# A change to a kernel

A Trainium2 kernel in raw Bass. Each change is traced through the code before it is run; then its result is given, and at the end why.

## The inputs

From the reference program:

~~~python
D_MODEL = 1024
BATCH = 1
SEQ = 256
DEPTH = 2
HEAD_DIM = 64
GROUP_HEADS = 4
GROUP_WIDTH = GROUP_HEADS * HEAD_DIM
N_GROUPS = 4
MIX_WIDTH = N_GROUPS * GROUP_WIDTH
ROPE_THETA = 10000.0
EPS = 1e-6
Q_BLOCK = 128
NEG = -1e30
MLA_Q_RANK = 192
MLA_KV_RANK = 128
MLA_NOPE = 64
MLA_ROPE = 32
MLA_V = 64
MLA_QK = MLA_NOPE + MLA_ROPE
SWA_KV_HEADS = 2
WINDOW = 128
MOBA_BLOCK = 256
MOBA_TOPK = 3
D_FF = 2816
CONV_WIDTH = 3
PLE_DIM = 256
SB_COLS = 3 * GROUP_WIDTH
MLA_COLS = MLA_Q_RANK + MLA_KV_RANK + MLA_ROPE
SWA_COLS = GROUP_WIDTH + 2 * SWA_KV_HEADS * HEAD_DIM
MOBA_COLS = 3 * GROUP_WIDTH
OFF_SB = 0
OFF_MLA = OFF_SB + SB_COLS
OFF_SWA = OFF_MLA + MLA_COLS
OFF_MOBA = OFF_SWA + SWA_COLS
N_IN = OFF_MOBA + MOBA_COLS
kernel_name = 'hybrid_parallel_head_groups_block'
_drawn_inputs = setup_inputs
def setup_inputs(seed: int = 0) -> dict:
    key = jax.random.key(seed)
    ks = jax.random.split(key, 32)
    f32 = jnp.float32
    def nrm(k, shape, fan_in):
        return jax.random.normal(k, shape, f32) * (fan_in ** -0.5)
    def gain(k, shape):
        return 1.0 + 0.05 * jax.random.normal(k, shape, f32)
    L = DEPTH
    return {
        'x': jax.random.normal(ks[0], (BATCH, SEQ, D_MODEL), f32),
        'p': jax.random.normal(ks[1], (DEPTH, BATCH, SEQ, PLE_DIM), f32),
        'positions': jnp.tile(jnp.arange(SEQ, dtype=jnp.int32)[None, :], (BATCH, 1)),
        'attn_norm': gain(ks[2], (L, D_MODEL)),
        'w_in': nrm(ks[3], (L, D_MODEL, N_IN), D_MODEL),
        'mla_q_norm': gain(ks[4], (L, MLA_Q_RANK)),
        'mla_w_uq': nrm(ks[5], (L, MLA_Q_RANK, GROUP_HEADS * MLA_QK), MLA_Q_RANK),
        'mla_kv_norm': gain(ks[6], (L, MLA_KV_RANK)),
        'mla_w_ukv': nrm(ks[7], (L, MLA_KV_RANK, GROUP_HEADS * (MLA_NOPE + MLA_V)), MLA_KV_RANK),
        'mla_q_gain': gain(ks[8], (L, MLA_QK)),
        'mla_k_gain': gain(ks[9], (L, MLA_QK)),
        'swa_q_gain': gain(ks[10], (L, HEAD_DIM)),
        'swa_k_gain': gain(ks[11], (L, HEAD_DIM)),
        'swa_sinks': 0.5 * jax.random.normal(ks[12], (L, GROUP_HEADS), f32),
        'moba_q_gain': gain(ks[13], (L, HEAD_DIM)),
        'moba_k_gain': gain(ks[14], (L, HEAD_DIM)),
        'group_norm': gain(ks[15], (L, MIX_WIDTH)),
        'w_o': nrm(ks[16], (L, MIX_WIDTH, D_MODEL), MIX_WIDTH * 2 * DEPTH),
        'ffn_norm': gain(ks[17], (L, D_MODEL)),
        'w_up': nrm(ks[18], (L, D_MODEL, 2 * D_FF), D_MODEL),
        'conv_w': nrm(ks[19], (L, CONV_WIDTH, 2 * D_FF), CONV_WIDTH),
        'conv_b': 0.01 * jax.random.normal(ks[20], (L, 2 * D_FF), f32),
        'w_down': nrm(ks[21], (L, D_FF, D_MODEL), D_FF * 2 * DEPTH),
        'ple_proj': nrm(ks[22], (L, PLE_DIM, D_MODEL), PLE_DIM * 2 * DEPTH),
        'ple_gate': nrm(ks[23], (L, D_MODEL, D_MODEL), D_MODEL),
    }
def setup_inputs(seed=0):
    import zlib
    import numpy as np
    out = dict(_drawn_inputs(seed))
    spreads = {}
    factors = {'mla_q_norm': 4.667,
     'mla_q_gain': 4.278,
     'mla_k_gain': 4.526,
     'swa_q_gain': 4.066,
     'swa_k_gain': 4.485,
     'swa_sinks': 64.0,
     'moba_q_gain': 4.8,
     'moba_k_gain': 4.567,
     'conv_b': 8.0}
    for name, (base, spread) in spreads.items():
        noise = np.random.default_rng([zlib.crc32(name.encode()), seed]).standard_normal(out[name].shape)
        drawn = base * np.exp(spread * noise) if base else spread * noise
        out[name] = __import__('jax').numpy.asarray(drawn.astype(out[name].dtype))
    for name, factor in factors.items():
        out[name] = (out[name] * factor).astype(out[name].dtype)
    return out
~~~

## The kernel

This version passes the check below. Parts that the changes do not touch are left out, as marked.

~~~python
from contextlib import ExitStack
import numpy as np
import concourse.bass as bass
from concourse import mybir
F32 = mybir.dt.float32
F32R = mybir.dt.float32r
BF16 = mybir.dt.bfloat16
I32 = mybir.dt.int32
ALU = mybir.AluOpType
ACT = mybir.ActivationFunctionType
AX = mybir.AxisListType
P = 128
D = 1024
SEQ = 256
DEPTH = 2
TT = SEQ // P
KT = D // P
H = 4
HD = 64
GW = H * HD
# ... lines 21 to 24 left out
NOPE, PE_DIM = 64, 32
QK = NOPE + PE_DIM
# ... lines 27 to 31 left out
OFF_MOBA = OFF_SWA + GW + 2 * 2 * HD
# ... lines 33 to 36 left out
S_MLAQ, S_MLAK = 256, 256 + QK
S_QN = S_MLAK + QK
# ... lines 39 to 77 left out
_at = [0]
def _cols(n):
    _at[0] += n
    return _at[0] - n
ST_X = _cols(8)
ST_L = _cols(8)
ST_PE = _cols(2)
ST_M = _cols(32)
ST_B = _cols(32)
ST_S = _cols(24)
RS_MLA, RS_MOBA, RS_SWA = _cols(8), _cols(8), _cols(8)
MX = _cols(8)
NB = _cols(8)
SNK = _cols(8)
DENS = [_cols(8) for _ in range(3)]
RDEN = _cols(8)
ST_G = _cols(16)
ST_ALL = _at[0]
GROUP_ORDER = [SB, MLA, MOBA, SWA]
PER_LAYER = {
    "x_squared": 8, "roots": 12, "hn_ready": 4, "xT_ready": 12, "hT_ready": 4, "diag_made": 1, "row_root": 1,
    "xT_high": 12, "xT_low": 12, "pr_ready": 6, "squared": 7, "sums_ready": 4, "ssk_ready": 1,
    "lat_done": 2, "lat_T": 2, "cT_ready": 2, "mla_up": 2, "mla_up_ready": 4, "v_ready": 6,
    "mla_qk": 2, "mla_T": 2, "mT_ready": 4, "rrow_ready": 1, "uq_zero": 1, "up_high": 2, "up_low": 2, "cT_low": 2, "proj_high": 2, "proj_low": 2, "mla_high": 1, "mla_low": 1, "sbq_high": 1, "sbq_low": 1, "moba_qk": 1,
    "moba_T": 2, "mobaT_ready": 6, "swa_qk": 1, "swa_T": 2, "swaT_ready": 6, "sbT_ready": 3,
    "scores_ready": 9, "softmax_bias": 9, "sink_arg": 3,
    "sink_exp": 1, "probs_ready": 24, "probs_T": 9, "pt_ready": 9, "pv_ready": 4,
    "group_out": 4, "group_sq": 8, "group_done": 4, "sb_z": 3, "sb_abs": 3, "sb_exp": 3,
    "sb_log": 3, "sb_soft": 3, "sp_high": 3, "sp_low": 3, "sb_minus": 3, "sb_probs": 3, "groups_T": 4, "mix_ready": 4, "mix_low": 4,
    "wo_done": 3, "x_mid": 4, "low_copied": 2 * STEPS, "halves_summed": 2 * STEPS, "tap2": 4 * STEPS, "tap1": 4 * STEPS, "conv_done": 4 * STEPS,
    "silu": STEPS, "prod": STEPS, "g_high": STEPS, "g_low": STEPS,
    "proj_done": 3, "pp_ready": 4, "down_done": 3, "x_mlp": 4, "gate_ready": 3, "sigmoid": 4, "ple_term": 4,
    "x_done": 4, "tables": 1, "sg_landed": 16, "uq_landed": 16, "uq2_landed": 16,
    "ukv_landed": 16, "conv_landed": 16, "p_landed": 16, "ng_landed": 16,
}
PAIRED = (0, 2, 1, 3)
GROUPED = (0, 1, 2, 3)
EVEN_ODD = ((slice(0, HD), slice(0, H, 2)), (slice(HD, P), slice(1, H, 2)))
LOW_HIGH = ((slice(0, HD), slice(0, 2)), (slice(HD, P), slice(2, H)))
PART_BANKS = (5, 4, 6)
PART_COLS = (slice(512, 1024), slice(0, 512), slice(1024, 1536))
PARTS = 3
AT_START, AT_MIDDLE, AT_GATE = (4, 5, 6, 7), (0, 1, 2, 3), (4, 5, 6, 7)
PROJ_BANKS = (4, 6, 5, 7)
def part_heads(order, part):
    if part == 1:
        return slice(0, H)
    heads = order[part:part + 2]
    return slice(H + heads[0], H + heads[1] + 1, heads[1] - heads[0])
def build(nc, x_in, p_cols, positions, w_in, w_uq, w_ukv, attn_cols, norm_gains,
          small_gains, w_o, w_up, conv_cols, w_down, ple_proj, ple_gate, out):
    with ExitStack() as ctx:
# ... lines 130 to 141 left out
        hT = sb("hT", [P, KT, SEQ])
        hT_hl = sb("hT_hl", [P, KT * 2 * SEQ + UP_AT], F32R)
        sb("hT_edge", [P, 256 - UP_AT])
        gT_h = sb("gT_h", [P, 2, 2, SEQ], F32R)
        gT_l = sb("gT_l", [P, 2, 2, SEQ], F32R)
        with nc.sbuf_tensor("pT_l", [P, 2, SEQ], F32R) as pT_l:
            pass
        pT = sb("pT", [P, 2, SEQ])
        pT_h = sb("pT_h", [P, 2, SEQ], F32R)
        ng = sb("ng", [P, 2 * D])
        gcol = sb("gcol", [P, DEPTH, KT])
        rrow = sb("rrow", [P, SEQ])
        sg = sb("sg", [P, S_ROW])
        with nc.sbuf_tensor("uq_l", [P, 2, H * QK], F32R) as uq_l:
            pass
        uq = sb("uq", [P, 2, H * QK])
        with nc.sbuf_tensor("ukv_l", [P, H * 2 * HD], F32R) as ukv_l:
            pass
        ukv = sb("ukv", [P, H * 2 * HD])
        ukv_h = sb("ukv_h", [P, H * 2 * HD], F32R)
        conv = sb("conv", [P, 4, 2 * FT])
        ident = sb("ident", [P, P])
        ident_b = sb("ident_b", [P, P], BF16)
        causal = sb("causal", [P, P], BF16)
        above = sb("above", [P, P], BF16)
# ... lines 167 to 170 left out
        inv_freq = sb("inv_freq", [P, HD // 2])
        pos_i = sb("pos_i", [P, TT], I32)
        pos_f = sb("pos_f", [P, TT])
        rope_c = sb("rope_c", [P, TT, HD])
        rope_s = sb("rope_s", [P, TT, HD])
        rope_c32 = sb("rope_c32", [P, TT, PE_DIM])
        rope_s32 = sb("rope_s32", [P, TT, PE_DIM])
        gc = sb("gc", [P, 4, TT, HD])
        gs = sb("gs", [P, 4, TT, HD])
        pr = sb("pr", [P, 2, TT, 512])
        kpe = sb("kpe", [P, TT, PE_DIM])
        with nc.sbuf_tensor("g_late", [P, 2, STEPS - EARLY, 2, SEQ], F32R) as g_late:
# ... lines 183 to 185 left out
        mT = sb("mT", [P, 2, H, SEQ])
        v_moba = sb("v_moba", [P, TT, GW])
        v_swa = sb("v_swa", [P, TT, 2 * HD])
        v_sb = sb("v_sb", [P, TT, GW])
        rot = sb("rot", [P, TT, 512])
        uq_h = sb("uq_h", [P, 2, H * QK], F32R)
        tmp = sb("tmp", [P, 1024])
        qk_moba = sb("qk_moba", [P, H + 2, SEQ])
        qk_swa = sb("qk_swa", [P, H + 1, SEQ])
        qk_sb = sb("qk_sb", [P, H + 2, SEQ])
# ... lines 196 to 203 left out
        ps = ctx.enter_context(nc.psum_tensor("ps", [P, 8, 512], F32))
        mk = hT[:].rearrange("p k n -> p (k n)")[:, 0:TT * H * QK].rearrange(
# ... lines 206 to 216 left out
        hT_all, hU_all = (hT_hl[:, a:a + KT * 2 * SEQ].rearrange("p (k a n) -> p k a n", k=KT, a=2)
# ... lines 218 to 229 left out
        low_halves = [a[:, H:H + 2, :] for a in (qk_sb, qk_moba)]
# ... lines 231 to 245 left out
        F = {name: sem(name) for name in PER_LAYER}
# ... lines 247 to 256 left out
        def quarter(i):
            t, half = divmod(i, 2)
            return t, slice(half * 512, (half + 1) * 512)
# ... lines 260 to 273 left out
        def _(sp):
            for t in range(TT):
                sp.dma_start(x[:, t, :], x_in[0, t * P:(t + 1) * P, :]).then_inc(x_landed[t], 16)
            for layer in range(DEPTH):
# ... lines 278 to 284 left out
                def rows(w, k, n):
# ... lines 286 to 290 left out
                for u, (c, w, k, n) in enumerate(WIN_PARTS):
                    load(rows(w_in, k, n)[:, :, c:c + w], u)
                    if layer == 0 and u == M_SB_K:
                        load_small(sp, 0)
                for n, (k, m) in enumerate(WO_ROWS):
                    load(rows(w_o, k, m), U_WO + n)
                load(rows(ple_proj, 0, 2), U_PROJ)
# ... lines 298 to 302 left out
                for s in range(STEPS):
                    load(rows(w_down, 2 * s, 2), U_DOWN + s)
                for n, (k, m) in enumerate(GATE_ROWS):
                    load(rows(ple_gate, k, m), U_GATE + n)
# ... lines 307 to 312 left out
        def _(pool):
            for t, v in ((neg_half, -0.5), (ident, 0.0), (causal, 0.0), (above, 0.0),
                         (neg_tri, -1.0), (neg_ones, -1.0)):
                pool.memset(t[:], v).then_inc(consts_made, 1)
            for j in range(HD // 2):
                freq = float(np.float32(ROPE_THETA ** (-2.0 * j / HD)))
# ... lines 319 to 321 left out
            for t, op, fill, sign in ((ident, ALU.not_equal, 1.0, 1), (causal, ALU.is_ge, NEG, 1),
                                      (above, ALU.is_gt, NEG, -1), (neg_tri, ALU.is_ge, 0.0, 1)):
# ... lines 324 to 327 left out
            pool.tensor_copy(ident_b[:], ident[:]).then_inc(consts_made, 1)
# ... lines 329 to 339 left out
            for layer in range(DEPTH):
# ... lines 341 to 362 left out
                def heads_root(a, kh, rs, n):
                    m = TT * (H + kh)
                    pool.wait_ge(F["sums_ready"], base["sums_ready"] + n)
                    chained(mean(a, m, HD))
                    chained(inverse_root(a, m))
                    r = stat(a + m, m).rearrange("p (t h) -> p t h", t=TT)
                    query_scale(rs, r[:, :, 0:H], HD)
                if layer == 0:
                    pool.memset(uq[QR - P:P, 1, :], 0.0).then_inc(consts_made, 1)
                    pool.wait_ge(consts_made, 13)
                    for z in (qk_sb, qk_moba, qk_swa):
# ... lines 374 to 381 left out
                def make_tables():
                    for i, c in enumerate((S_SWAQ, S_SWAK, S_MOBAQ, S_MOBAK)):
                        def gain(a, n):
                            return sg[:, a:a + n].unsqueeze(1).broadcast_to([P, TT, n])
                        for o, table, g in (
                                (gc[:, i], rope_c[:], gain(c, HD)),
# ... lines 388 to 403 left out
                chained(mean(ST_M, 16, QK))
                chained(inverse_root(ST_M, 16))
                query_scale(RS_MLA, stat(ST_M + 16, 8).rearrange("p (t h) -> p t h", t=TT), QK)
# ... lines 407 to 419 left out
        def _(act):
# ... lines 421 to 425 left out
            for layer in range(DEPTH):
# ... lines 427 to 441 left out
                def x_high(n, banks, quarters=range(4)):
                    for k in quarters:
                        t, half = divmod(k, 2)
                        c = slice(4 * half, 4 * half + 4), slice(t * P, (t + 1) * P)
# ... lines 446 to 466 left out
                def exps(g, rs, den, order=PAIRED, parts=range(PARTS)):
# ... lines 468 to 471 left out
                    for part in parts:
                        act.wait_ge(F["softmax_bias"], base["softmax_bias"] + PARTS * g + part + 1)
                        cols = range(ST_ALL)[part_heads(order, part)]
                        w = PART_COLS[part]
                        w = (w.stop - w.start) // len(cols)
                        for i, col in enumerate(cols):
# ... lines 478 to 547 left out
                for t in range(TT):
                    copied(mq[:, t].rearrange("p h n -> p (h n)"), ps[:, 4 + 2 * t, 0:H * QK],
# ... lines 550 to 553 left out
                act.activation(rot[:, :, 0:H * QK], mq.rearrange("p t h n -> p t (h n)"),
# ... lines 555 to 563 left out
                for b in range(3):
                    c = slice(b * 512, (b + 1) * 512)
                    act.wait_ge(F["sb_z"], base["sb_z"] + b + 1)
                    act.activation(sb_e[:, c], ps[:, 4 + b, :], ACT.Abs).then_inc(F["sb_abs"], 1)
                for b in range(3):
                    c = slice(b * 512, (b + 1) * 512)
# ... lines 570 to 572 left out
                for b in range(3):
                    c = slice(b * 512, (b + 1) * 512)
# ... lines 575 to 582 left out
                def mT_out(t):
                    for a in range(2):
                        copied(mT[0:QK, a, :, t * P:(t + 1) * P],
                               ps[0:QK, a, :].rearrange("p (k n) -> p k n", k=H),
# ... lines 587 to 596 left out
                for b in range(3):
                    c = slice(b * 512, (b + 1) * 512)
# ... lines 599 to 613 left out
                for t in range(TT):
                    for rows, heads in EVEN_ODD:
                        copied(qk_moba[rows, heads, t * P:(t + 1) * P],
                               ps[rows, t, 0:256].rearrange("p (k n) -> p k n", k=2),
                               "moba_T", 1 + t, "mobaT_ready")
                    copied(qk_moba[:, H:H + 2, t * P:(t + 1) * P],
# ... lines 620 to 625 left out
                for t in range(TT):
                    for rows, heads in LOW_HIGH:
                        copied(qk_swa[rows, heads, t * P:(t + 1) * P],
                               ps[rows, 2 + t, 0:256].rearrange("p (k n) -> p k n", k=2),
                               "swa_T", 1 + t, "swaT_ready")
                    copied(qk_swa[:, H, t * P:(t + 1) * P], ps[:, 2 + t, 256:384],
# ... lines 632 to 643 left out
                exps(2, RS_SWA, DENS[2], GROUPED)
                act.wait_ge(F["sink_arg"], base["sink_arg"] + PARTS)
# ... lines 646 to 664 left out
                def low_half(s, half):
                    bank = 4 * (1 - s % 2) + 2 * half
                    unit_done(act, layer, unit_up(s, half))
                    act.activation(low_halves[half], ps[:, bank:bank + 2, SEQ:2 * SEQ], ACT.Copy
                                   ).then_inc(F["low_copied"], 1)
                def taps(s, half):
                    par, bank = s % 2, 4 * (1 - s % 2) + 2 * half
                    act.wait_ge(F["halves_summed"], base["halves_summed"] + 2 * s + half + 1)
                    for j in range(2):
                        f = s * 2 + half * FT + j
                        act.activation(cv[par][:, 2 * half + j, :], ps[:, bank + j, 0:SEQ],
# ... lines 676 to 723 left out
        def _(pe):
            pe.sem_inc(w_used, RING)
            pe.wait_ge(consts_made, 12)
            for layer in range(DEPTH):
# ... lines 728 to 737 left out
                def split_product(dst, a_h, a_l, b_h, b_l, start, stop):
                    pe.matmul(dst, a_h, b_h, start=start, stop=False, skip_group_check=True)
                    pe.matmul(dst, a_h, b_l, start=False, stop=False, skip_group_check=True)
                    return pe.matmul(dst, a_l, b_h, start=False, stop=stop,
                                     skip_group_check=True)
                def project_tile(u, t, banks, col, quarters=None, part=None):
                    (slot, high), (_, w, k0, n) = unit(u), WIN_PARTS[u]
                    if quarters is not None:
                        pe.wait_ge(F["hT_ready"], base["hT_ready"] + 2 * t + quarters + 1)
                    for i in part or range(n):
                        k, c, tok = k0 + i, slice(i * w, (i + 1) * w), slice(t * P, (t + 1) * P)
                        o = ps[:, banks[t], col:col + w]
                        if u in WHOLE:
                            mm = pe.matmul(o, hT[:, k, tok], raw[:, slot, c], start=k == 0,
                                           stop=k == KT - 1, skip_group_check=True)
# ... lines 753 to 761 left out
                def project_T(u, bank, columns=range(2), blocks=range(KT), halves=False):
                    slot, high = (u % DEEP, w_high(u)) if halves else unit(u)
                    for j in columns:
                        for k in blocks:
                            c = slice(k * 256 + j * P, k * 256 + (j + 1) * P)
                            mm = split_product(ps[:, bank, j * 256:(j + 1) * 256],
# ... lines 768 to 774 left out
                        if ready:
                            pe.wait_ge(F[ready[0]], base[ready[0]] + ready[1] + k + 1)
                        elif layer:
                            pe.wait_ge(F["x_done"], 4 * (layer - 1) + k + 1)
                        else:
                            pe.wait_ge(x_landed[t], 16)
                        for j in range(4):
                            c = (4 * half + j) * P
                            mm = pe.transpose(ps[:, banks[k], j * P:(j + 1) * P],
                                              src[:, t, c:c + P], ident[:])
                        mm.then_inc(F["xT_ready"], 1)
                def wide(u, n, k0, act_h, act_l, first, last, name=None):
                    slot, high = unit(u)
                    for b in range(4):
                        t, half = divmod(b, 2)
                        tok = slice(t * P, (t + 1) * P)
                        for k in range(n):
                            c = slice(k * D + half * 512, k * D + half * 512 + 512)
                            mm = split_product(ps[:, b, :],
                                               act_h[:, k0 + k, tok], act_l[:, k0 + k, tok],
                                               high[:, c], wl[:, slot, c],
                                               first and k == 0, last and k == n - 1)
# ... lines 797 to 803 stand in the diff
                            pe.matmul(o, q(h)[:, 0:P], k(h)[:, 0:P], start=(h == 0), stop=False,
                                      skip_group_check=True)
                            mm = pe.matmul(o, ident_b[:], causal[:], start=False, stop=True,
                                           skip_group_check=True)
                        return mm
                    def tile_1(heads, bank):
                        for i, h in enumerate(heads):
# ... lines 811 to 826 stand in the diff
                        for j in range(4):
                            c = PART_COLS[part].start + j * P
                            mm = pe.transpose(ps[:, PART_BANKS[part], j * P:(j + 1) * P],
                                              pb[:, c:c + P], ident[:])
                        mm.then_inc(F["probs_T"], 1)
                def pv(g, v, bank, order=PAIRED):
                    for part in range(PARTS):
                        pe.wait_ge(F["pt_ready"], base["pt_ready"] + PARTS * g + part + 1)
                        if part == 1:
                            for h in range(H):
                                pe.matmul(ps[:, bank, h * HD:(h + 1) * HD],
                                          pt[:, h * P:(h + 1) * P], v(h, 0), start=True,
                                          stop=True, skip_group_check=True)
                            continue
                        for i, h in enumerate(order[part:part + 2]):
                            for k in range(TT):
                                c = PART_COLS[part].start + i * 256 + k * P
                                mm = pe.matmul(ps[:, bank, 256 + h * HD:256 + (h + 1) * HD],
                                               pt[:, c:c + P], v(h, k), start=(k == 0),
                                               stop=(k == TT - 1), skip_group_check=True)
                    mm.then_inc(F["pv_ready"], 1)
                def latent_B(t, lows):
                    tok = slice(t * P, (t + 1) * P)
# ... lines 850 to 852 left out
                    for i in range(KT // 2):
                        k, c = KT // 2 + i, slice(i * MLA_COLS, (i + 1) * MLA_COLS)
                        o = ps[:, t, 0:MLA_COLS]
                        if lows:
                            mm = pe.matmul(o, hT_l[:, k, tok], pt_r[:, c], start=False,
                                           stop=k == KT - 1, skip_group_check=True)
                        else:
                            pe.matmul(o, hT_h[:, k, tok], pt_r[:, c], start=False, stop=False,
                                      skip_group_check=True)
                            pe.matmul(o, hT_h[:, k, tok], wl[:, M_MLA_B, c], start=False,
                                      stop=False, skip_group_check=True)
# ... lines 864 to 886 left out
                pe.matmul(ps[:, 7, 256:512], neg_ones[:], tmp[:, 768:1024], start=True,
                          stop=True, skip_group_check=True).then_inc(F["row_root"], 1)
                project_T(M_SB_K, 3, columns=(0,))
                for t in range(TT):
                    pe.wait_ge(F["lat_done"], base["lat_done"] + t + 1)
                    for n, (c, w) in enumerate(((0, P), (P, QR - P), (QR, KVR))):
                        mm = pe.transpose(ps[0:w, 4 + t, n * P:(n + 1) * P], pr[:, 0, t, c:c + w],
                                          ident[:])
                    mm.then_inc(F["lat_T"], 1)
                project_T(M_SB_K, 3, columns=(1,))
                if layer == 0:
                    pe.wait_ge(consts_made, 16)
                pe.wait_ge(F["up_low"], base["up_low"] + 2)
                pe.wait_ge(F["cT_low"], base["cT_low"] + 2)
                pe.wait_ge(F["rrow_ready"], base["rrow_ready"] + 1)
                for t in range(TT):
                    tok = slice(t * P, (t + 1) * P)
                    o = ps[:, 4 + 2 * t, 0:H * QK]
                    for k in range(2):
                        split_product(o, cT_h[:, k, tok], cT_l[:, k, tok], uq_h[:, k, :],
                                      uq_l[:, k, :], k == 0, k == 1)
                    split_product(ps[:, 5 + 2 * t, :], cT_h[:, 2, tok], cT_l[:, 2, tok],
                                  ukv_h[:], ukv_l[:], True, True).then_inc(F["mla_up"], 1)
                pe.wait_ge(F["pr_ready"], base["pr_ready"] + 2)
                project(M_SB_V, (0, 1), 0)
                pe.wait_ge(F["sbT_ready"], base["sbT_ready"] + 3)
                project(M_MOBA_A, (2, 3), 0)
# ... lines 914 to 933 stand in the diff
                        for h in range(H):
                            mm = pe.transpose(ps[0:QK, a, h * P:(h + 1) * P], src[:, t, h, :],
                                              ident[:])
                    mm.then_inc(F["mla_T"], 1)
                pe.wait_ge(F["v_ready"], base["v_ready"] + 2)
                pe.wait_ge(F["mla_qk"], base["mla_qk"] + 2)
                mla_T(0)
                project_tile(M_SWA_A, 0, SWA_BANKS, 0)
                pe.wait_ge(F["pr_ready"], base["pr_ready"] + 3)
                project_tile(M_SWA_A, 1, SWA_BANKS, 0)
                pe.wait_ge(F["mT_ready"], base["mT_ready"] + 2)
                mla_T(1)
                pe.wait_ge(signs_made, 2)
                pe.wait_ge(F["sp_low"], base["sp_low"] + 3)
                for b in range(2):
                    for j in range(2):
                        i = 2 * b + j
                        h = PAIRED[i]
                        o = ps[:, 4 + b, j * 256:(j + 1) * 256]
                        pe.matmul(o, neg_tri_r[:], sp_h[b][:, j * 256:(j + 1) * 256],
                                  start=False, stop=False, skip_group_check=True)
                        pe.matmul(o, neg_tri_r[:], pt_r[:, i * 256:(i + 1) * 256],
                                  start=False, stop=False, skip_group_check=True)
                        pe.matmul(o[:, P:256], neg_ones_r[:], sp_h[2][:, h * P:(h + 1) * P],
                                  start=False, stop=False, skip_group_check=True)
                        mm = pe.matmul(o[:, P:256], neg_ones_r[:],
                                       pt_r[:, 1024 + h * P:1024 + (h + 1) * P], start=False,
                                       stop=True, skip_group_check=True)
                    mm.then_inc(F["sb_minus"], 1)
                pe.matmul(ps[:, 6, :], neg_tri_r[:], sp_h[2], start=False, stop=False,
                          skip_group_check=True)
                pe.matmul(ps[:, 6, :], neg_tri_r[:], pt_r[:, 1024:1536], start=False, stop=True,
                          skip_group_check=True).then_inc(F["sb_minus"], 1)
# ... lines 967 to 969 left out
                for t in range(TT):
                    for h in range(H):
                        o = ps[:, 3, t * 256 + h * HD:t * 256 + (h + 1) * HD]
                        c = PAIRED.index(h) * 256 + t * P
                        mm = pe.matmul(o, sb_e[:, c:c + P], v_sb[:, 0, h * HD:(h + 1) * HD],
                                       start=True, stop=(t == 0), skip_group_check=True)
                        if t == 1:
                            mm = pe.matmul(o, sb_e[:, 1024 + h * P:1024 + (h + 1) * P],
                                           v_sb[:, 1, h * HD:(h + 1) * HD], start=False,
                                           stop=True, skip_group_check=True)
# ... lines 980 to 989 left out
                def project_out(n, banks=range(4)):
# ... lines 991 to 994 left out
                    for b in banks:
                        t, half = divmod(b, 2)
                        cols = [slice(k * D + half * 512, k * D + half * 512 + 512)
                                for k in range(m)]
                        tok = slice(t * P, (t + 1) * P)
                        if last and b == 0:
                            for k, c in enumerate(cols):
                                pe.matmul(ps[:, b, :], act_h[:, k0 % 2 + k, tok], high[:, c],
                                          start=False, stop=False, skip_group_check=True)
                                pe.matmul(ps[:, b, :], act_h[:, k0 % 2 + k, tok], wl[:, slot, c],
                                          start=False, stop=False, skip_group_check=True)
                            pe.wait_ge(F["mix_low"], base["mix_low"] + 4)
                            for k, c in enumerate(cols):
                                mm = pe.matmul(ps[:, b, :], act_l[:, k0 % 2 + k, tok], high[:, c],
                                               start=False, stop=k == m - 1,
                                               skip_group_check=True)
                        else:
                            for k, c in enumerate(cols):
                                mm = split_product(ps[:, b, :], act_h[:, k0 % 2 + k, tok],
                                                   act_l[:, k0 % 2 + k, tok], high[:, c],
                                                   wl[:, slot, c], n == 0 and k == 0,
                                                   last and k == m - 1)
                        if last and b < 3:
                            mm.then_inc(F["wo_done"], 1)
# ... lines 1019 to 1025 stand in the diff
                        mm = pe.transpose(ps[:, t, j * P:(j + 1) * P], rot[:, t, j * P:(j + 1) * P],
                                          ident[:])
                    mm.then_inc(F["moba_T"], 1)
                pe.wait_ge(F["pr_ready"], base["pr_ready"] + 6)
                pe.wait_ge(F["v_ready"], base["v_ready"] + 4)
                project_tile(M_MOBA_V, 0, (2, 3), 0)
                group_T(0)
                project_tile(M_MOBA_V, 1, (2, 3), 0, part=range(0, 4))
                probs_T(0)
                project_tile(M_MOBA_V, 1, (2, 3), 0, part=range(4, KT))
                pe.wait_ge(F["mix_low"], base["mix_low"] + 1)
                pv(0, lambda h, k: mkv[:, k, h, NOPE:], 7)
                pe.wait_ge(F["v_ready"], base["v_ready"] + 6)
                pe.wait_ge(F["swa_qk"], base["swa_qk"] + 1)
                for t in range(TT):
                    for j in range(3):
                        mm = pe.transpose(ps[:, 2 + t, j * P:(j + 1) * P],
# ... lines 1043 to 1049 stand in the diff
                group_T(1)
                project_out(0, (3,))
# ... lines 1052 to 1058 stand in the diff
                probs_T(2)
                pe.wait_ge(F["mix_low"], base["mix_low"] + 3)
                pv(2, lambda h, k: v_swa[:, k, (h // 2) * HD:(h // 2 + 1) * HD], 7,
                   GROUPED)
                project_out(2)
                project_out(3, (0, 1, 2))
                group_T(3)
                project_out(3, (3,))
                def project_p(n):
                    slot, _ = unit(U_PROJ)
                    t, half = divmod(n, 2)
                    for k in range(2):
                        c = slice(k * D + half * 512, k * D + half * 512 + 512)
                        tok = slice(t * P, (t + 1) * P)
                        mm = split_product(ps[:, PROJ_BANKS[n], :], pT_h[:, k, tok],
                                           pT_l[:, k, tok], proj_h[:, c], wl[:, slot, c],
                                           k == 0, k == 1)
                    if n < 3:
                        mm.then_inc(F["proj_done"], 1)
                    else:
                        mm.then_inc(w_used, 1)
                pe.wait_ge(F["mix_ready"], base["mix_ready"] + 4)
# ... lines 1081 to 1088 left out
                def up(s, half):
# ... lines 1090 to 1092 left out
                    for j in range(2):
# ... lines 1094 to 1096 left out
                        bank = 4 * (1 - s % 2) + 2 * half + j
                        o, o_l, both = ps[:, bank, 0:SEQ], ps[:, bank, SEQ:2 * SEQ], ps[:, bank, :]
                        cols = [slice(k * 256 + j * P, k * 256 + (j + 1) * P)
                                for k in range(KT)]
                        if s == 0 and half == 0 and j == 0:
                            pe.wait_ge(F["xT_low"], base["xT_low"] + 5)
                            for k, c in enumerate(cols):
                                if k % 4 == 0:
                                    pe.wait_ge(F["xT_high"], base["xT_high"] + 7 + k // 4)
                                pe.matmul(o, high[:, c], hU_h[:, k, :], start=k == 0,
                                          stop=False, skip_group_check=True)
                                pe.matmul(o, wl[:, slot, c], hU_h[:, k, :], start=False,
                                          stop=False, skip_group_check=True)
                            for k, c in enumerate(cols):
                                if k % 4 == 0:
                                    pe.wait_ge(F["xT_low"], base["xT_low"] + 7 + k // 4)
                                pe.matmul(o_l, high[:, c], hU_l[:, k, :], start=False,
                                          stop=k == KT - 1, skip_group_check=True)
                            continue
                        for k, c in enumerate(cols):
                            pe.matmul(both, high[:, c], hU_all[:, k].rearrange("p a n -> p (a n)"), start=k == 0,
                                      stop=False, skip_group_check=True)
                            mm = pe.matmul(o, wl[:, slot, c], hU_h[:, k, :], start=False,
                                           stop=k == KT - 1, skip_group_check=True)
# ... lines 1121 to 1131 left out
                for t in range(TT):
                    tok = slice(t * P, (t + 1) * P)
                    pe.wait_ge(F["xT_high"], base["xT_high"] + 8 + 2 * t + 1)
                    for half in range(2):
                        o = ps[:, 2 * t + half, :]
                        for k in range(GATE_ROWS[0][1]):
                            c = slice(k * D + half * 512, k * D + half * 512 + 512)
                            pe.matmul(o, hT_h[:, k, tok], high[:, c], start=k == 0,
                                      stop=False, skip_group_check=True)
                            pe.matmul(o, hT_h[:, k, tok], wl[:, slot, c], start=False,
                                      stop=False, skip_group_check=True)
                    pe.wait_ge(F["xT_low"], base["xT_low"] + 8 + 2 * t + 2)
                    for half in range(2):
                        o = ps[:, 2 * t + half, :]
                        for k in range(GATE_ROWS[0][1]):
                            c = slice(k * D + half * 512, k * D + half * 512 + 512)
                            mm = pe.matmul(o, hT_l[:, k, tok], high[:, c], start=False,
                                           stop=False, skip_group_check=True)
                mm.then_inc(w_used, 1)
                wide(U_GATE + 1, GATE_ROWS[1][1], GATE_ROWS[1][0], hT_h, hT_l, False, False)
                def gate(n, t, half):
                    (k0, m), (slot, high), b = GATE_ROWS[n], unit(U_GATE + n), 2 * t + half
                    tok = slice(t * P, (t + 1) * P)
                    for k in range(m):
                        c = slice(k * D + half * 512, k * D + half * 512 + 512)
# ... lines 1157 to 1173 left out
        def _(dve):
# ... lines 1175 to 1214 left out
            def turned(layer, k):
# ... lines 1216 to 1218 left out
                c = slice(4 * half, 4 * half + 4)
# ... lines 1220 to 1223 left out
            for layer in range(DEPTH):
# ... lines 1225 to 1232 left out
                def x_low(n, banks, quarters=range(4)):
                    for k in quarters:
                        t, half = divmod(k, 2)
                        o = (slice(None), slice(4 * half, 4 * half + 4), slice(t * P, (t + 1) * P))
# ... lines 1237 to 1242 left out
                def rotate(i, c, n):
                    w = HD // 2
                    def view(ap):
                        return ap[:, :, c:c + n * HD].rearrange("p t (h n) -> p t h n", h=n)
                    src, r, o = view(pr[:, 1]), view(rot), view(tmp2)
                    last = tt(r, src, gc[:, i].unsqueeze(2).broadcast_to([P, TT, n, HD]), ALU.mult)
# ... lines 1249 to 1254 left out
                def rotated(kh, name):
# ... lines 1256 to 1258 left out
                    for t in range(TT):
                        order = [ap[:, t, 0:GW].rearrange("p (a b n) -> p b a n", a=2, b=2)
                                 for ap in (rot, tmp2)]
                        tt(pr[:, 1, t, 0:GW].rearrange("p (b a n) -> p b a n", a=2, b=2),
                           *order, ALU.add)
                    n = slice(GW, GW + kh * HD)
# ... lines 1265 to 1284 left out
                def head_sums(a, kh, squares, k):
                    sums_made(dve.tensor_reduce(
                        stat(a, TT * (H + kh)),
                        squares[:, :, 0:(H + kh) * HD].rearrange("p t (h n) -> p t h n", n=HD),
                        AX.X, ALU.add), k)
                def keys_scaled(a, kh, root):
# ... lines 1291 to 1293 left out
                    k = pr[:, 1, :, GW:GW + kh * HD].rearrange("p t (h n) -> p t h n", h=kh)
                    chained(tt(k, k, r[:, :, H:H + kh].unsqueeze(3).broadcast_to([P, TT, kh, HD]),
                               ALU.mult))
                def row_max(g, rs, order=PAIRED, sinks=None):
                    if g:
                        dve.wait_ge(F["probs_ready"], base["probs_ready"] + 8 * g)
                    for part in range(PARTS):
                        heads = part_heads(order, part)
# ... lines 1302 to 1304 left out
                        dve.wait_ge(F["scores_ready"], base["scores_ready"] + PARTS * g + part + 1)
# ... lines 1306 to 1308 left out
                        if sinks is None:
                            stt(col(NB), col(MX), -1.0, col(rs), ALU.mult, ALU.mult
                                ).then_inc(F["softmax_bias"], 1)
# ... lines 1312 to 1316 left out
                        ts(col(NB), col(MX), -1.0, None, ALU.mult
                           ).then_inc(F["softmax_bias"], 1)
                        tt(col(SNK), sink, col(MX), ALU.subtract).then_inc(F["sink_arg"], 1)
# ... lines 1320 to 1331 left out
                def divided(n, bank, den, pv_n):
                    dve.wait_ge(F["pv_ready"], base["pv_ready"] + pv_n)
                    chained(dve.reciprocal(stat(RDEN, 8), stat(den, 8)))
                    tt(out_heads(n), ps[:, bank, :].rearrange("p (t h n) -> p t h n", t=TT, h=H),
                       stat(RDEN, 8).rearrange("p (t h) -> p t h", t=TT).unsqueeze(3)
                       .broadcast_to([P, TT, H, HD]), ALU.mult).then_inc(F["group_out"], 1)
# ... lines 1338 to 1370 left out
                def rope32(o, src, scratch, shape):
# ... lines 1372 to 1377 left out
                    at = [slice(None)] * (len(shape))
                    for a in range(2):
                        last = tt(two[(*at, slice(a * 16, a * 16 + 16))],
                                  src[(*at, slice(16 - a * 16, 32 - a * 16))],
# ... lines 1382 to 1385 left out
                chained(tt(kp, pr[:, 0, :, QR + KVR:MLA_COLS],
                           sg[:, S_MLAK + NOPE:S_MLAK + QK].unsqueeze(1)
# ... lines 1388 to 1392 left out
                for t in range(TT):
                    for j, (c, w, g) in enumerate(((0, QR, S_QN), (QR, KVR, S_KVN))):
# ... lines 1395 to 1403 left out
                for t in range(TT):
                    dve.wait_ge(F["cT_ready"], base["cT_ready"] + t + 1)
                    tok = slice(t * P, (t + 1) * P)
                    tt(cT_l[:, :, tok], ps[:, 4 + t, 0:384].rearrange("p (k n) -> p k n", k=3),
                       cT_h[:, :, tok].bitcast(F32), ALU.subtract).then_inc(F["cT_low"], 1)
                def sb_rooted(rows, heads, bank, scale):
                    c = ps[rows, bank, :].rearrange("p (k n) -> p k n", k=2)
                    stt(qk_sb[rows, heads, :], c, scale,
                        rrow[rows].unsqueeze(1).broadcast_to([rows.stop - rows.start, 2, SEQ]),
# ... lines 1413 to 1418 left out
                for rows, heads in EVEN_ODD:
                    sb_rooted(rows, heads, 2, HD ** -0.5)
                unit_done(dve, layer, M_SB_K)
                sb_rooted(slice(0, P), slice(H, H + 2), 3, 1.0)
                low(5)
                dve.wait_ge(F["squared"], base["squared"] + 5)
                dve.tensor_reduce(stat(ST_M, 8),
                                  rot[:, :, 0:H * QK].rearrange("p t (h n) -> p t h n", n=QK),
# ... lines 1427 to 1431 left out
                chained(tt(q8, q8, sg[:, S_MLAQ:S_MLAQ + QK].unsqueeze(1)
                           .broadcast_to([P, 8, QK]), ALU.mult))
                qpe = mq[:, :, :, NOPE:QK]
# ... lines 1435 to 1444 left out
                tt(mk[:, :, :, NOPE:QK], kpe[:].unsqueeze(2).broadcast_to([P, TT, H, PE_DIM]),
# ... lines 1446 to 1449 left out
                for b in range(3):
                    c = slice(b * 512, (b + 1) * 512)
# ... lines 1452 to 1458 left out
                for b in range(3):
                    c = slice(b * 512, (b + 1) * 512)
# ... lines 1461 to 1495 left out
                row_max(2, RS_SWA, GROUPED, S_SINK)
# ... lines 1497 to 1520 left out
                def summed(s, half):
                    bank = 4 * (1 - s % 2) + 2 * half
                    dve.wait_ge(F["low_copied"], base["low_copied"] + 2 * s + half + 1)
                    o = ps[:, bank:bank + 2, 0:SEQ]
                    tt(o, o, low_halves[half], ALU.add).then_inc(F["halves_summed"], 1)
                    dve.wait_ge(F["halves_summed"], base["halves_summed"] + 2 * s + half + 1)
                def taps(s, half):
                    par, bank = s % 2, 4 * (1 - s % 2) + 2 * half
                    for tap, name, before in ((1, "tap1", "tap2"), (0, "conv_done", "tap1")):
                        d = 2 - tap
                        for j in range(2):
                            i = 2 * half + j
                            f = s * 2 + half * FT + j
                            o = cv[par][:, i, d:SEQ]
                            dve.wait_ge(F[before], base[before] + s * 4 + i + 1)
                            stt(o, ps[:, bank + j, 0:SEQ - d], conv[:, tap, f:f + 1], o,
# ... lines 1537 to 1573 left out
def kernel(x, p, positions, attn_norm, w_in, mla_q_norm, mla_w_uq, mla_kv_norm, mla_w_ukv,
# ... lines 1575 to 1587 left out
    p_cols = a["p"][:, 0].transpose(0, 2, 1).reshape(DEPTH, PLE // P, P, SEQ).transpose(0, 2, 1, 3)
# ... lines 1589 to 1597 left out
    out = nc.dram_tensor("out", (1, SEQ, D), F32, kind="ExternalOutput").ap()
# ... lines 1599 to 1601 left out
~~~

## The check

Each version is built for the chip and then run in the instruction-level simulator with its race detector on. The run must end, and the outputs must be finite and agree with the reference within bounds. A version can fail by a data race, a semaphore race, a deadlock, NaN or inf, wrong values, a read of memory that it has not written, or a refusal by the build. The simulator fills memory that was never written with NaN and refuses most reads of bytes that still belong to an earlier tile.

## Change 1, to the kernel above

~~~diff
--- before.py
+++ after.py
@@ -797,7 +797,7 @@
                         if b < 3 and name:
                             mm.then_inc(F[name], 1)
                     mm.then_inc(w_used, 1)
-                def scores(g, q, k, prev_mask, order=PAIRED):
+                def scores(g, q, k):
                     def tile_0(heads):
                         for h in heads:
                             o = ps[:, 4, h * P:(h + 1) * P]
@@ -811,16 +811,43 @@
                             o = ps[:, bank, i * 256:(i + 1) * 256]
                             pe.matmul(o, q(h)[:, P:SEQ], k(h)[:, 0:SEQ], start=(i == 0),
                                       stop=False, skip_group_check=True)
-                            if prev_mask is not None:
-                                pe.matmul(o[:, 0:P], ident_b[:], prev_mask[:], start=False,
-                                          stop=True, skip_group_check=True)
                             mm = pe.matmul(o[:, P:256], ident_b[:], causal[:], start=False,
                                            stop=True, skip_group_check=True)
                         return mm
-                    tile_0(order[0:2])
-                    tile_1(order[0:2], 5).then_inc(F["scores_ready"], 1)
-                    tile_0(order[2:4]).then_inc(F["scores_ready"], 1)
-                    tile_1(order[2:4], 6).then_inc(F["scores_ready"], 1)
+                    tile_0(PAIRED[0:2])
+                    tile_1(PAIRED[0:2], 5).then_inc(F["scores_ready"], 1)
+                    tile_0(PAIRED[2:4]).then_inc(F["scores_ready"], 1)
+                    tile_1(PAIRED[2:4], 6).then_inc(F["scores_ready"], 1)
+                def half_scores(q, k, prev_mask, order):
+                    for i in range(4):
+                        pe.matmul(ps[:, 4, i * P:(i + 1) * P], ident_b[:], causal[:],
+                                  start=(i == 0), stop=False, skip_group_check=True)
+                    for bank in (5, 6):
+                        for i in range(2):
+                            o = ps[:, bank, i * 256:(i + 1) * 256]
+                            if prev_mask is not None:
+                                pe.matmul(o[:, 0:P], ident_b[:], prev_mask[:], start=(i == 0),
+                                          stop=False, skip_group_check=True)
+                            pe.matmul(o[:, P:256], ident_b[:], causal[:],
+                                      start=(i == 0 and prev_mask is None), stop=False,
+                                      skip_group_check=True)
+                    def tile_0(i):
+                        h = order[i]
+                        return pe.matmul(ps[:, 4, h * P:(h + 1) * P], q(h)[:, 0:P], k(h)[:, 0:P],
+                                         start=False, stop=True, skip_group_check=True)
+                    def tile_1(i):
+                        h, j = order[i], i % 2
+                        return pe.matmul(ps[:, 5 + i // 2, j * 256:(j + 1) * 256],
+                                         q(h)[:, P:SEQ], k(h)[:, 0:SEQ], start=False, stop=True,
+                                         skip_group_check=True)
+                    tile_0(2)
+                    tile_1(0)
+                    tile_0(3)
+                    tile_1(1).then_inc(F["scores_ready"], 1)
+                    tile_1(2)
+                    tile_0(0)
+                    tile_1(3)
+                    tile_0(1).then_inc(F["scores_ready"], 2)
                 def probs_T(g):
                     for part, used in enumerate((2, 6, 8)):
                         pe.wait_ge(F["probs_ready"], base["probs_ready"] + 8 * g + used)
@@ -914,20 +941,27 @@
                 pe.wait_ge(F["mla_up_ready"], base["mla_up_ready"] + 4)
                 for b in range(2):
                     for j in range(2):
-                        h = PAIRED[2 * b + j]
-                        o = ps[:, 4 + b, j * 256:(j + 1) * 256]
-                        pe.matmul(o, qk_sb[:, H + h // 2, 0:P], qk_sb[:, h, :],
+                        pe.matmul(ps[:, 4 + b, j * 256:j * 256 + P], ident_b[:], above[:],
                                   start=(j == 0), stop=False, skip_group_check=True)
-                        mm = pe.matmul(o[:, 0:P], ident_b[:], above[:], start=False, stop=True,
-                                       skip_group_check=True)
-                    mm.then_inc(F["sb_z"], 1)
-                for i, h in enumerate(PAIRED):
-                    o = ps[:, 6, h * P:(h + 1) * P]
-                    pe.matmul(o, qk_sb[:, H + h // 2, P:SEQ], qk_sb[:, h, P:SEQ],
+                for i in range(4):
+                    pe.matmul(ps[:, 6, i * P:(i + 1) * P], ident_b[:], above[:],
                               start=(i == 0), stop=False, skip_group_check=True)
-                    mm = pe.matmul(o, ident_b[:], above[:], start=False, stop=True,
-                                   skip_group_check=True)
-                mm.then_inc(F["sb_z"], 1)
+                def sb_keys(i, tile):
+                    h = PAIRED[i]
+                    rows = slice((h % 2) * HD, (h % 2 + 1) * HD)
+                    o = (ps[:, 6, h * P:(h + 1) * P] if tile else
+                         ps[:, 4 + i // 2, (i % 2) * 256:(i % 2 + 1) * 256])
+                    return pe.matmul(o, qk_sb[rows, H + h // 2, tile * P:(tile + 1) * P],
+                                     qk_sb[rows, h, tile * P:SEQ], start=False, stop=False,
+                                     skip_group_check=True)
+                sb_keys(2, 1)
+                sb_keys(0, 0)
+                sb_keys(3, 1)
+                sb_keys(1, 0).then_inc(F["sb_z"], 1)
+                sb_keys(2, 0)
+                sb_keys(0, 1)
+                sb_keys(3, 0).then_inc(F["sb_z"], 1)
+                sb_keys(1, 1).then_inc(F["sb_z"], 1)
                 project(M_MOBA_B, (2, 3), 0)
                 def mla_T(t):
                     for a, src in ((0, mq), (1, mk)):
@@ -1019,7 +1053,7 @@
                     if b == 3:
                         mm.then_inc(w_used, 1)
                 pe.wait_ge(F["mT_ready"], base["mT_ready"] + 4)
-                scores(0, lambda h: mT[0:QK, 0, h, :], lambda h: mT[0:QK, 1, h, :], None)
+                scores(0, lambda h: mT[0:QK, 0, h, :], lambda h: mT[0:QK, 1, h, :])
                 pe.wait_ge(F["moba_qk"], base["moba_qk"] + 1)
                 for t in range(TT):
                     for j in range(4):
@@ -1043,7 +1077,9 @@
                                           pr[:, 1, t, j * P:(j + 1) * P], ident[:])
                     mm.then_inc(F["swa_T"], 1)
                 pe.wait_ge(F["mobaT_ready"], base["mobaT_ready"] + 6)
-                scores(1, lambda h: qk_moba[:, h, :], lambda h: qk_moba[:, H + h // 2, :], None)
+                half_scores(lambda h: qk_moba[(h % 2) * HD:(h % 2 + 1) * HD, h, :],
+                            lambda h: qk_moba[(h % 2) * HD:(h % 2 + 1) * HD, H + h // 2, :],
+                            None, PAIRED)
                 project_out(0, (0, 1))
                 pe.wait_ge(F["swaT_ready"], base["swaT_ready"] + 6)
                 project_out(0, (2,))
@@ -1052,7 +1088,9 @@
                 probs_T(1)
                 pe.wait_ge(F["mix_low"], base["mix_low"] + 2)
                 pv(1, lambda h, k: v_moba[:, k, h * HD:(h + 1) * HD], 7)
-                scores(2, lambda h: qk_swa[:, h, :], lambda h: qk_swa[:, H, :], above, GROUPED)
+                half_scores(lambda h: qk_swa[(h // 2) * HD:(h // 2 + 1) * HD, h, :],
+                            lambda h: qk_swa[(h // 2) * HD:(h // 2 + 1) * HD, H, :],
+                            above, GROUPED)
                 project_out(1, (0, 1, 2))
                 group_T(2)
                 project_out(1, (3,))
~~~

### Trace

1. The diff, in order.
 - `scores` loses `prev_mask` and `order` and stays for group 0 only: banks 4, 5, 6, three `scores_ready` increments.
 - `half_scores` is new: masks go into banks 4, 5, 6 first, then eight 64-row products; `scores_ready` rises by 1 and then by 2.
 - The SB block gets masks first, then `sb_keys` on 64 rows; `sb_z` is incremented three times.
 - The call for group 0 drops `None`.
 - Group 1 (`qk_moba`) and group 2 (`qk_swa`) call `half_scores` with 64-row slices.

2. `scores` for group 0. The left-out mask branch was never entered with `None`, and `PAIRED` was the default. The group adds three to `scores_ready` as before, and its only printed call passes four arguments, which the new signature takes.

3. Do 64 rows hold the whole product? For MOBA the copies use `EVEN_ODD`: rows 0:64 hold heads 0 and 2, rows 64:128 hold heads 1 and 3. The new slice `(h % 2) * HD` gives rows 64:128 for h=1, and `H + h // 2` gives key plane 4, whose upper half is the second head of that pair. For SB, `sb_rooted` uses the same `EVEN_ODD`, and `sb_keys` uses the same rule. For SWA, `LOW_HIGH` puts heads 0, 1 low and heads 2, 3 high; `(h // 2) * HD` agrees, with one key plane `H` carrying two key heads. The dropped rows were the query's other half, which previously had to add nothing. Stationary and moving operands start at the same partition, 0 or 64, in every call. Values agree.

4. Accumulation bits in `half_scores`, group 1 (`prev_mask` None). Bank 4: i=0 has `start=True` over columns 0:128 and clears the bank; i=1..3 find clear bits and overwrite; all 512 columns are then set. The four `tile_0` products add. Bank 5: i=0 writes columns 128:256 with `start=(i == 0 and prev_mask is None)`, true; i=1 writes 384:512. `tile_1(0)` then writes 0:256 with `start=False`: columns 0:128 have clear bits and are overwritten, 128:256 add. Bank 6 is the same.
 Group 2 (`above`): the first mask at columns 0:128 carries the start and the causal start is False, so exactly one clear per bank. All columns get a mask, then a product. The Trainium skill's PSUM page states this rule, per quadrant and column, with the clear covering the whole bank.

5. Does mask-first change numbers? Where the mask is 0, 0 plus the score is the score; where it is -1e30, the sum rounds to that magnitude in either order. Nothing changes.

6. SB block bits. Banks 4 and 5: j=0 starts and covers 0:128, j=1 covers 256:384. `sb_keys(0, 0)` covers 0:256: it adds below 128 and overwrites above. Bank 6: four masks cover 512 columns, and the products add. Every column is written before ACT's `Abs`, and every bit is set before the later `neg_tri_r` matmuls add. All keys have `stop=False`; is a read then refused? The old code left columns 128:256 with only `stop=False` at that same read, and the skill says a synchronised read of a partial sum is allowed and that `last_mm` has no effect.

7. `sb_z` order. Calls as (head, rows, bank): (1, high, 6), (0, low, 4), (3, high, 6), (2, low, 4) inc to 1; (1, high, 5), (0, low, 6), (3, high, 5) inc to 2; (2, low, 6) inc to 3. ACT waits b+1 and reads bank 4+b. At 1, bank 4 has both its products; at 2, bank 5 has both; at 3, bank 6 has four. The skill says matmuls complete in program order, so one increment covers those before it. While ACT reads bank 4, PE writes 5, 6 and then 2, 3.

8. Can two row tiles write one bank at once? The skill says this is an error between different row tiles. In SB, bank 6 is written from high rows by heads 1 and 3, later from low rows by heads 0 and 2. Between head 3's bank 6 product (128 columns) and head 0's stand head 2 (low, bank 4, 256 columns) and head 1 (high, bank 5). Head 0 needs the low rows, busy for 256 columns after head 3 began, and cannot start before head 1's bank 5 product, which itself needs the high rows freed by head 3. So the two do not overlap. Neighbours always differ in bank: 6/4, 6/4, 5/6, 5/6.
 In `half_scores`, `PAIRED`: `tile_0(2)` high/4, `tile_1(0)` low/5, `tile_0(3)` high/4, `tile_1(1)` low/5, `tile_1(2)` high/6, `tile_0(0)` low/4, `tile_1(3)` high/6, `tile_0(1)` low/4. Bank 4 passes from high to low behind `tile_1(1)`, of 256 columns on the low rows, and behind `tile_1(2)` on the high rows. `GROUPED` gives the same pattern, with heads 2, 3 high. Masks use all 128 rows, so they conflict with both row tiles.

9. `scores_ready` counts. The first increment comes at `tile_1(1)`: bank 5 complete, and part 0 reads `PART_BANKS[0]` = 5. The last product adds 2, so parts 1 (bank 4) and 2 (bank 6) are released together, after all writes. Per layer 3+3+3 = 9, matching `"scores_ready": 9`. Is an engine increment of 2 legal? The skill's overview says compute semaphores increment by 1. `then_inc` takes a count, and `pe.sem_inc(w_used, RING)` is a sequencer op, so no printed engine increment shows a 2. This stays a small open risk.

10. Reuse of banks 4 to 6. `half_scores` for group 1 follows `pv(0, ...)`, which waits for all three `pt_ready` parts, hence the copies out of banks 5, 4, 6. Group 2 follows `pv(1, ...)`. SB follows `mla_up_ready` + 4, the copies out of banks 4 to 7. The removed blocks held no waits, so moving masks forward crosses none. `ident_b`, `above` and `causal` were used at the same places, after `consts_made` 16. `pv` keeps bank 7.

11. Operands: bf16 masks and fp32 products share an fp32 bank as before. Slices of 64 partitions at 0 and 64 are legal row positions. No storage grows.

12. Weighing: the riskiest access is bank 4 or 6 written from both row halves, closed by the interleaving in step 8. The remaining doubt is the increment of 2, where the printed code shows only that a count is accepted. The forecast is a pass.

Verdict before the run: it passes the check (chance of passing: 80 in 100).

### Result

The version failed with a data race.

~~~text
PsumBankConflict: PSUM bank conflict (core 0): PE WRITE(ps) and the earlier PE WRITE(ps) both use PSUM bank 6, partitions 0-31, and nothing orders them: the earlier instruction is PE instruction #236 and engine PE is only synchronized with PE instructions through #153. PSUM collision: two Tensor Engine matmuls from different row tiles (stationary operands at SBUF partitions 64 and 0, tiling mode 64x128) write the same PSUM bank quadrant (partitions 0-127 and 0-127) without ordering. The PE array runs different row tiles of one tiling mode concurrently; on trn2 this is NRT error 1004 (PSUM_COLLISION) at 4 or more fp32 columns per matmul and silently wrong sums at 1-2 columns.
Prior Instruction I-2042 :  PE Matmult out=[dt.float32@ps_set+3456:[[4096, 128], [1, 128]]] in=[dt.float32@qk_sb_set+99200:[[1536, 64], [1, 128]], dt.float32@qk_sb_set+99712:[[1536, 64], [1, 128]]] start_tensor_calc=False stop_tensor_calc=False tile_size=(64, 128) tile_position=(64, 0) 
Current Instruction I-2045 :  PE Matmult out=[dt.float32@ps_set+3072:[[4096, 128], [1, 128]]] in=[dt.float32@qk_sb_set+128:[[1536, 64], [1, 128]], dt.float32@qk_sb_set+1152:[[1536, 64], [1, 128]]] start_tensor_calc=False stop_tensor_calc=False tile_size=(64, 128) tile_position=(0, 0) 
~~~

## Trying a fix

The prior write is `sb_keys(3, 1)`: `ps` offset 3456 is 6*512 + 384, head 3, read from partition 64. The current write is `sb_keys(0, 1)`: offset 3072, head 0, from partition 0. Both write bank 6 from different row tiles in 64x128 mode. Step 8 saw this hand-over and closed it by the time products occupy their rows; interleaving supplies no completion wait, and PE is synchronized only through #153. The 64-row slices set this off. A repair can make PE wait for the high-row writes before the first low-row write. `sb_keys(1, 0)` already increments `sb_z` after both, so waiting for that count needs no new semaphore. `half_scores` has the same slip in bank 4, between `tile_0(3)` and `tile_0(0)`, in both its calls; there `tile_1(1)` increments `scores_ready`. Banks 5 and 6 there, like SB banks 4 and 5, have one row half each.

~~~diff
--- before.py
+++ after.py
@@ -819,5 +819,5 @@
                     tile_0(PAIRED[2:4]).then_inc(F["scores_ready"], 1)
                     tile_1(PAIRED[2:4], 6).then_inc(F["scores_ready"], 1)
-                def half_scores(q, k, prev_mask, order):
+                def half_scores(g, q, k, prev_mask, order):
                     for i in range(4):
                         pe.matmul(ps[:, 4, i * P:(i + 1) * P], ident_b[:], causal[:],
@@ -846,4 +846,5 @@
                     tile_1(1).then_inc(F["scores_ready"], 1)
                     tile_1(2)
+                    pe.wait_ge(F["scores_ready"], base["scores_ready"] + PARTS * g + 1)
                     tile_0(0)
                     tile_1(3)
@@ -960,4 +961,5 @@
                 sb_keys(1, 0).then_inc(F["sb_z"], 1)
                 sb_keys(2, 0)
+                pe.wait_ge(F["sb_z"], base["sb_z"] + 1)
                 sb_keys(0, 1)
                 sb_keys(3, 0).then_inc(F["sb_z"], 1)
@@ -1078,5 +1080,5 @@
                     mm.then_inc(F["swa_T"], 1)
                 pe.wait_ge(F["mobaT_ready"], base["mobaT_ready"] + 6)
-                half_scores(lambda h: qk_moba[(h % 2) * HD:(h % 2 + 1) * HD, h, :],
+                half_scores(1, lambda h: qk_moba[(h % 2) * HD:(h % 2 + 1) * HD, h, :],
                             lambda h: qk_moba[(h % 2) * HD:(h % 2 + 1) * HD, H + h // 2, :],
                             None, PAIRED)
@@ -1089,5 +1091,5 @@
                 pe.wait_ge(F["mix_low"], base["mix_low"] + 2)
                 pv(1, lambda h, k: v_moba[:, k, h * HD:(h + 1) * HD], 7)
-                half_scores(lambda h: qk_swa[(h // 2) * HD:(h // 2 + 1) * HD, h, :],
+                half_scores(2, lambda h: qk_swa[(h // 2) * HD:(h // 2 + 1) * HD, h, :],
                             lambda h: qk_swa[(h // 2) * HD:(h // 2 + 1) * HD, H, :],
                             above, GROUPED)
~~~

Each wait sits between the last high-row and the first low-row write of the shared bank, and counts an increment that PE issued after the high-row writes. The counts are `sb_z` 1 and `scores_ready` 4 and 7 within a layer, all produced earlier, so no wait can block forever. The later increments follow the waits. The increment of 2 was built but lies beyond the failure, as does the rest of `half_scores`; both are small risks, and a pass is expected. Chance of passing: 88 in 100.

The patched version passed the check.

The run confirms that the version passes with the three waits of each layer, which two added lines make because `half_scores` is called twice; it did not run on a chip. It does not prove the `half_scores` wait separately, since no run had the SB wait alone. The patch cures the fault and keeps the 64-row products. The waits cover slightly more than the rule needs: `sb_z` and `scores_ready` also make PE wait for `sb_keys(1, 0)` and `tile_1(1)`, one product later than the last high-row write to the shared bank.

## Why change 1 failed

The rule that decides the case is on the Trainium skill's PSUM page: different row tiles may not write one bank at the same time, and software must order them. Before the change, each of these products used all 128 rows, so there was one row tile and queue order was enough.

Harm on a chip is unclear. The page makes simultaneous writes an error. The skill also says matmuls start and complete in order, which alone does not keep two of them apart in time. The runs shown do not settle whether these two, with two matmuls between them, would overlap on a chip. Not run on a chip.

The trace in hindsight. Step 8 found the right bank and the right heads, then closed the question with a timing argument: "So the two do not overlap." It assumed that column counts and a busy row half order two row tiles. The skill's sentence that software must "ensure synchronization between them" was at hand, and the printed block has no wait from `sb_keys(2, 1)` to `sb_keys(1, 1)`.

The same step excused `half_scores`, where bank 4 passes between row halves without a wait. The failing run stopped before that second instance; the patched version orders it too.

Step 12's "closed by the interleaving in step 8" falls with it. Step 2 has a slip that played no part in the failure: after the change the call of `scores` passes three arguments, not four, and three is what the new signature takes.

Step 9's doubt about an increment of 2 was not a fault: the patched version keeps `.then_inc(F["scores_ready"], 2)`. The mask order and row slices of steps 3 to 6 also remain in it.

To carry over. When a change narrows matmul operands to row tiles of the PE array, here of 64 partitions, list for each PSUM bank and quadrant which row tiles of one tiling mode write it. Wherever it passes from one such row tile to another, check that a wait or an explicit drain makes the later write follow the completion of the earlier one. Matmuls to other banks in between do not count as that order for the checker.
